# A change to a kernel

A Trainium2 kernel in raw Bass. Each change is traced through the code before it is run; then its result is given, and at the end why.

## The inputs

From the reference program:

~~~python
D_MODEL = 1024
BATCH = 1
SEQ = 256
DEPTH = 2
CHUNK = 64
N_MIXERS = 2
HEAD_SIZE = 64
N_HEADS = D_MODEL // HEAD_SIZE
D_FF = 4 * D_MODEL
CONV_WIDTH = 3
D_DECAY_LORA = 64
D_AAA_LORA = 64
D_MV_LORA = 32
D_GATE_LORA = 160
N_CONV_LAYERS = (DEPTH + 1) // 2
N_RWKV_LAYERS = DEPTH // 2
N_VRES = max(N_RWKV_LAYERS - 1, 0)
N_MOD = 6
NORM_EPS = 1e-6
GN_EPS = 64e-5
Q_BLOCK = 128
HEAD_DIM = 64
A_HEADS = D_MODEL // HEAD_DIM
A_KV_HEADS = 4
IDX_HEADS = 8
IDX_DIM = 64
TOPK_MAX = 256
B_HEADS = D_MODEL // HEAD_DIM
D_FF_2 = 4 * D_MODEL
ROPE_THETA = 10000.0
EPS = 1e-6
N_A = DEPTH // 2
N_B = DEPTH - N_A
A_Q = A_HEADS * HEAD_DIM
A_KV = A_KV_HEADS * HEAD_DIM
A_QI = IDX_HEADS * IDX_DIM
A_IN = A_Q + 2 * A_KV + A_QI + IDX_DIM + IDX_HEADS
A_SPLITS = [A_Q, A_Q + A_KV, A_Q + 2 * A_KV, A_Q + 2 * A_KV + A_QI, A_Q + 2 * A_KV + A_QI + IDX_DIM]
B_QK = B_HEADS * HEAD_DIM
B_KV_IN = 2 * B_QK + B_HEADS
_drawn_inputs = setup_inputs
def setup_inputs(seed=0):
    out = dict(first_inputs(seed))
    for name, value in second_inputs(seed + 1).items():
        if name != "x":
            out[name + "_2"] = value
    return out
def setup_inputs(seed=0):
    import zlib
    import numpy as np
    out = dict(_drawn_inputs(seed))
    spreads = {}
    factors = {'rw_w1': 6.603,
     'rw_w2': 5.769,
     'rw_a0': 2.797,
     'rw_a1': 3.127,
     'rw_a2': 2.884,
     'rw_ln_w': 2.964,
     'rw_ln_b': 4.306,
     'g_kv_2': 29.45,
     'g_attn_b_2': 28.976,
     'g_mlp_2': 4.816,
     'g_final_2': 30.468}
    for name, (base, spread) in spreads.items():
        noise = np.random.default_rng([zlib.crc32(name.encode()), seed]).standard_normal(out[name].shape)
        drawn = base * np.exp(spread * noise) if base else spread * noise
        out[name] = __import__('jax').numpy.asarray(drawn.astype(out[name].dtype))
    for name, factor in factors.items():
        out[name] = (out[name] * factor).astype(out[name].dtype)
    return out
~~~

## The kernel

This version passes the check below. Parts that the changes do not touch are left out, as marked.

~~~python
import itertools
from contextlib import ExitStack
import concourse.bass as bass
import numpy as np
from concourse import mybir
ALU = mybir.AluOpType
ACT = mybir.ActivationFunctionType
F32 = mybir.dt.float32
F32R = mybir.dt.float32r
AX_X = mybir.AxisListType.X
P = 128
SEQ = 256
# ... lines 13 to 19 left out
PAIRS = HEADS // 2
SLOTS = PAIRS // 2
CHUNK = 64
CHUNKS = SEQ // CHUNK
# ... lines 24 to 52 left out
def constant_table():
# ... lines 54 to 81 left out
    tok = np.arange(QT)[None, :, None] * P + i[:, None, None]
# ... lines 83 to 86 left out
def build(nc, A, out):
    with ExitStack() as ctx:
# ... lines 89 to 137 left out
        def c_(name):
            lo, hi = CONST_COLS[name]
            i = max(i for i in range(3) if CONST_AT[i] <= lo)
            return const[i][:, lo - CONST_AT[i]:hi - CONST_AT[i]]
        ident, mean_w, ones_w, head_ones, head_mean, rot_w = (c_(n) for n in ("ident", "mean", "ones", "head_ones", "head_mean", "rot"))
        level_t = c_("level_t").rearrange("p (j q) -> p j q", j=6)
# ... lines 144 to 189 left out
        PACKED = [P, 2, CHUNKS, CHUNK]
        DOUBLE = [P, 2, CHUNKS, 2 * CHUNK]
# ... lines 192 to 202 left out
        v_tok, inv_t, bk_tok = [], [], []
# ... lines 204 to 207 left out
        nb_t, nk_t = ([pair_new(f"{n}{i}", DOUBLE) for i in range(2)] for n in ("nb_t", "nk_t"))
# ... lines 209 to 213 left out
        n_m = [scratch_new(f"n_m{i}", PACKED) for i in range(2)]
# ... lines 215 to 218 left out
        t1 = at("t1", PACKED, rstd_off)
# ... lines 220 to 250 left out
        acc_all = ctx.enter_context(nc.psum_tensor("acc", [P, 2, 2, 2, SEQ], F32))
        acc = [acc_all[:, i % 2, i // 2, :, :] for i in range(4)]
        un_pair = ctx.enter_context(nc.psum_tensor("un", [P, 2, 2, SEQ], F32))
        side_pair = ctx.enter_context(nc.psum_tensor("side", [P, 2, 2, SEQ], F32))
        un = [un_pair[:, i, :, :] for i in range(2)]
# ... lines 256 to 270 left out
        def flat(b):
            return b[:, :, :].rearrange("p a s -> p (a s)")
        def bank4(b):
            return b[:, :, :].rearrange("p a s -> p (a s)").rearrange("p (c q) -> p c q", c=CHUNKS)
# ... lines 275 to 306 left out
        U_RWV = add_dense(A["rw_w_rkv"][0, 2], D)
# ... lines 308 to 332 left out
        BESIDE_SLOT = (U_RWV + 2, U_RWV + 3)
# ... lines 334 to 341 left out
        SLOT_SET = (2, 0, 1, 0)
# ... lines 343 to 374 left out
        hi_made, lo_made, unit_done, un_free = (sem(n) for n in ("hi_made", "lo_made", "unit_done", "un_free"))
# ... lines 376 to 445 left out
        for n, step in enumerate(wkv_prepare):
# ... lines 447 to 452 left out
        def late(m, j):
            return joined(m, j)[:, :, 1, :]
        def wkv_steps(slot):
            for step, j, q in WKV_STEPS:
                chain_step = step in ("rhs", "u", "sy")
                if 0 <= slot - chain_step < SLOTS:
                    yield step, slot - chain_step, j, q
# ... lines 460 to 467 left out
        def pair_banks(b, p):
            if b == 0 and p == 1:
                return acc[2], acc[3]
            return (acc[0], acc[1]) if p < (PAIRS_BESIDE if b else A_BESIDE) else (un[0], un[1])
        four_banks = (acc[3], acc[2], acc[3], un[0])
        def two_pairs(b, at_=0):
            return flat(b)[:, at_:at_ + P].rearrange("p (q s) -> p q s", q=2)
        def half_bank(b, at_):
            return flat(b)[:, 2 * P * at_:2 * P * (at_ + 1)].rearrange("p (c q) -> p c q", c=CHUNKS)
# ... lines 477 to 483 left out
        def _(sp):
            def load_unit(u):
                if u >= NSTAGE:
                    sp.wait_ge(lo_made, 2 * (u - NSTAGE + 1))
                if u == BESIDE_SLOT[0] + NSTAGE:
                    sp.wait_ge(sem("y_done"), CHUNKS)
                if u == BESIDE_SLOT[1] + NSTAGE:
# ... lines 491 to 560 left out
        g_done, v_done, gk_done, tok_done, tok_out, inv_ready, lak_ready, chain_input = (
            sem(n) for n in ("g_done", "v_done", "gk_done", "tok_done", "tok_out", "inv_ready", "lak_ready", "chain_input"))
# ... lines 563 to 578 left out
        def _(pool):
# ... lines 580 to 582 left out
            def link(ins):
                count[0] += 1
                ins.then_inc(chain, 1)
                pool.wait_ge(chain, count[0])
# ... lines 587 to 607 left out
            def build_ar(s):
                if s == 2:
                    pool.wait_ge(lo_made, 2 * (BESIDE_SLOT[1] + 1))
# ... lines 611 to 615 left out
                G.tensor_tensor(m[:, :, 1:CHUNK], nkk[:, :, 1:CHUNK], wc[:, :, 0:CHUNK - 1], ALU.mult)
                link(G.tensor_tensor(m[:, :, CHUNK:2 * CHUNK], in_chunks(rw_r[:, t, :]), wc, ALU.mult))
# ... lines 618 to 634 left out
                G.tensor_tensor(rw_v[:, t, :], rw_v[:, t, :], g_wkv[:, t, :], ALU.mult).then_inc(bonus_gated, 1)
            def group_add(j):
                pool.wait_ge(scaled, j + 1)
                pool.wait_ge(bonus_gated, j + 1)
                t = slice(*GN_GROUPS[j])
                G.tensor_tensor(rw_k[:, t, :], rw_k[:, t, :], rw_v[:, t, :], ALU.add).then_inc(group_done, 1)
            pool.wait_ge(const_mid_in, 16)
            for s in range(SLOTS):
# ... lines 643 to 656 stand in the diff
                if s >= 2:
                    group_gate(s - 2)
                    group_add(s - 2)
                gate_products(s)
            group_weigh(2)
            group_gate(2)
            group_gate(3)
            group_add(2)
# ... lines 665 to 667 left out
            for r in range(N_ROPE):
# ... lines 669 to 674 left out
                if r in (ROPE_K, ROPE_Q, ROPE_Q + 1):
                    u = U_QA + 1 + r - ROPE_K
                    pool.wait_ge(rope_done, r + 1)
                    pool.wait_ge(lo_made, 2 * u)
                    for s in range(2):
# ... lines 680 to 682 left out
                        ins.then_inc(lo_made, 1)
# ... lines 684 to 692 left out
        def _(act):
            A_ = nc.scalar.activation
            def split_half(u, s):
# ... lines 696 to 703 left out
                if u == U_F:
                    A_(four_of(w_hi[u % 2], half), four_times(stage[u % NSTAGE], half), ACT.Copy).then_inc(hi_made, 1)
                    return
                A_(w_hi[u % 2][:, half, 0:n], stage[u % NSTAGE][:, half, 0:n], ACT.Copy).then_inc(hi_made, 1)
# ... lines 708 to 712 left out
            def link(ins):
                count[0] += 1
                ins.then_inc(chain, 1)
                act.wait_ge(chain, count[0])
# ... lines 717 to 735 left out
            def scale_high(n, a):
                if n in TURNED:
                    act.wait_ge(rms_ready, QT * n + a + 1)
                    A_(x_piece(xs_of(n), a, 1), x_piece(x, a, 1), ACT.Copy, scale=rms[:, a:a + 1]).then_inc(xs_high_made, 1)
# ... lines 740 to 777 left out
            def tiles_high(n, tiles, dst, gain_):
                for t in tiles:
# ... lines 780 to 782 left out
                    elif dst is z_hi:
                        act.wait_ge(h_lo_made, H_BASE[n] + h_lows(n, t if t < 4 else t + 2))
                    A_(dst[:, t, :], raw_tile(t), ACT.Copy, scale=gain_[:, t:t + 1]).then_inc(h_hi_made, 1)
# ... lines 786 to 813 left out
            def norm_split(n, gain_, shift, later=None, between=None):
                base = H_BASE[n]
                for t in range(KT):
# ... lines 817 to 824 left out
                    A_(h_hi[:, t, :], tmp[:, t, :], ACT.Copy).then_inc(h_hi_made, 1)
                if later is not None:
                    split(later)
            def row_copy(r, low, high):
                act.wait_ge(row_done, r + 1)
                A_(gate_rows[r][:, 0:HALF], flat(low), ACT.Copy)
                A_(gate_rows[r][:, HALF:D], flat(high), ACT.Copy).then_inc(row_out, 1)
            def z_split(zc, j):
                act.wait_ge(zf_ready, zf_count(zc))
                A_(z_hi[:, 2 * j:2 * j + 2, :], zf[zc % 2][:], ACT.Copy).then_inc(z_hi_made, 1)
            def evac(u, v, dst, scale=1.0):
                act.wait_ge(unit_done, u + 1)
                A_(dst, un[v % 2][:], ACT.Copy, scale=scale).then_inc(un_free, 1)
            def mlp(m, n_next, gain_next=None):
                u, v, zc = U_MLP[m], V_MLP[m], Z_MLP[m]
                for g in range(GROUPS):
                    for j in range(UPD):
                        uu = u + 2 * UPD * g + j
                        if m == 0:
                            act.wait_ge(unit_done, uu + 1)
                            A_(relu_b[j % 2][:], un[(v + j) % 2][:], ACT.Relu).then_inc(relu_ready, 1)
                        else:
                            act.wait_ge(unit_done, uu + 1)
                            A_(up_sum[j % 2][:], up_pair[j % 2][:, :, 1, :], ACT.Copy).then_inc(low_copied, 1)
# ... lines 849 to 859 left out
                        if g == 0 and m >= 2:
# ... lines 861 to 864 left out
                            elif j == 2:
# ... lines 866 to 871 left out
                    elif n_next in DEFERRED:
# ... lines 873 to 875 left out
            def copy_set(i):
# ... lines 877 to 885 left out
                A_(ada_row[i % 2][:], ada_sums(i)[:, i % 2, :], ACT.Copy).then_inc(ada_copied, 1)
# ... lines 887 to 894 left out
            for j in range(12):
# ... lines 896 to 902 left out
                if j == 9:
                    row_copy(0, acc[0], acc[1])
# ... lines 905 to 908 left out
            def mix_split(m):
                act.wait_ge(mix_ready, m + 1)
                A_(mix_dst[m // KT][:, m % KT, :], mixf[:, m % 4, :], ACT.Copy).then_inc(mix_hi, 1)
# ... lines 912 to 918 left out
            def wkv_build(s):
                if s:
                    act.wait_ge(built, s)
                t = slice(2 * s, 2 * s + 2)
                A_(w_cum[:], rw_c[:, t, :], ACT.Exp, scale=-DECAY).then_inc(exp_ready, 1)
                A_(w_inv[:], rw_c[:, t, :], ACT.Exp, scale=DECAY).then_inc(exp_ready, 1)
            def lora1_outs():
                act.wait_ge(lora1_done, 1)
                A_(lora_tok[:, :, 0:RD], side_row[:, :, 0:RD], ACT.Tanh).then_inc(lora1_out, 1)
                A_(lora_tok[:, :, RD:P], side_row[:, :, RD:P], ACT.Copy).then_inc(lora1_out, 1)
# ... lines 929 to 931 left out
            def lora1_turned_out():
                act.wait_ge(lora1_turned, 1)
                A_(lora_h[:, 0:2, :], stat_ps[:, :, :], ACT.Copy).then_inc(lora1_out, 1)
                A_(lora_h[:, 2, :], misc[:, 0, :], ACT.Copy).then_inc(lora1_out, 1)
            def lora2_outs(half):
                for n in range(4):
# ... lines 938 to 940 left out
                    A_(rw_a[:, t, :], acc[n // 2][:, n % 2, :], ACT.Sigmoid, bias=vecT[:, VEC_A0 + t:VEC_A0 + t + 1]).then_inc(lora2_out, 1)
                    A_(rw_c[:, t, :], acc[2 + n // 2][:, n % 2, :], ACT.Sigmoid, bias=vecT[:, VEC_W0 + t:VEC_W0 + t + 1]).then_inc(lora2_out, 1)
# ... lines 943 to 953 left out
            for j in range(8):
# ... lines 955 to 973 left out
                if j == 7:
# ... lines 975 to 977 left out
                    wkv_build(0)
                    inverse_norms(1)
            evac(U_RWV, V_RKV + 8, rw_v[:, 0:2, :])
            for k in range(4):
                act.wait_ge(lora2_done, 4 + k + 1)
                A_(g_wkv[:, 2 * k:2 * k + 2, :], acc[k][:], ACT.Copy).then_inc(lora2_out, 1)
            split(U_RWV + 2)
            evac(U_RWV + 1, V_RKV + 9, rw_v[:, 2:4, :])
            chunk_ends = rw_c[:].rearrange("p (t two) (c s) -> p two t c s", two=2, c=CHUNKS)[:, :, :, :, CHUNK - 1]
# ... lines 987 to 990 left out
            def cross_operands(s, half):
                if half == 0:
                    act.wait_ge(built, s + 1)
                    if s == 0:
                        act.wait_ge(lo_made, 2 * (BESIDE_SLOT[1] + 1))
                    if s >= 2:
                        act.wait_ge(y_done, CHUNKS * (s - 1))
                A_(ar_crossed[s][HEAD[1 - half]], ar[SLOT_AR[s]][HEAD[half], 1, :, :], ACT.Copy).then_inc(chain_input, 1)
            def value_evac(j, bank):
                act.wait_ge(unit_done, U_RWV + j + 1)
                act.wait_ge(sem("rw_ready"), 2)
                A_(rw_v[:, 2 * j:2 * j + 2, :], bank[:], ACT.Copy).then_inc(un_free, 1)
            def beside_steps(slot, n):
# ... lines 1004 to 1014 left out
                if slot < SLOTS and n in CROSSED_AT[min(slot, 1)]:
                    cross_operands(slot, CROSSED_AT[min(slot, 1)].index(n))
            def rw_split(j):
# ... lines 1018 to 1021 left out
                act.wait_ge(y_done, CHUNKS * (SLOTS - 1 if j < 2 else SLOTS))
                A_(z_hi[:, 2 * j:2 * j + 2, :], rw_k[:, 2 * j:2 * j + 2, :], ACT.Copy).then_inc(z_hi_made, 1)
            def group_step(step, j):
                t = slice(*GN_GROUPS[j])
                if step == "high":
                    rw_split(j)
                elif step == "square":
                    act.wait_ge(y_out, CHUNKS * (j + 1))
                    A_(rw_kk[:, t, :], y_wkv[:, t, :], ACT.Square).then_inc(ycsq_ready, 1)
                elif step == "ln":
                    act.wait_ge(gn_var_done, j + 1)
                    link(A_(rw_kk[:, t, :], gn_bank[:, :, :], ACT.Ln, bias=eps_group))
                elif step == "exp":
                    link(A_(rw_kk[:, t, :], rw_kk[:, t, :], ACT.Exp, scale=-0.5))
                elif step == "square_root":
                    A_(rw_r[:, t, :], rw_kk[:, t, :], ACT.Square).then_inc(gv_root, 1)
                else:
                    act.wait_ge(bonus_ready, j + 1)
                    for t in (2 * j, 2 * j + 1):
                        ins = A_(rw_v[:, t, :], rw_v[:, t, :], ACT.Identity, bias=vecT[:, VEC_LNB + t:VEC_LNB + t + 1])
                    ins.then_inc(bonus_shifted, 1)
# ... lines 1043 to 1054 stand in the diff
                            A_(late(x_crossed[to, q, :, :].rearrange("p c s -> p (c s)"), j),
                               late(inv_t[SLOT_SET[s]][rows, q, 2:4, :].rearrange("p c s -> p (c s)"), j), ACT.Copy)
                        act.wait_ge(t1_done, 10 * s + 2 * (j - 1) + q + 1)
                        A_(t1[:, q, :, :].rearrange("p (k c) s -> p k (c s)", k=2), level_banks(q, 0), ACT.Copy).then_inc(t1_out, 1)
                    elif step == "t1":
                        act.wait_ge(t1_done, 10 * s + 2 * (j - 1) + q + 1)
                        A_(t1[:, q, :, :], half_bank(acc[q], 0), ACT.Copy).then_inc(t1_out, 1)
# ... lines 1062 to 1067 stand in the diff
                    elif step == "u":
                        if 0 < j < CHUNKS - 1:
                            act.wait_ge(state_ready, (CHUNKS - 1) * s + j)
                            for m in range(2):
                                ins = A_(state_kept[:, m, :], state[(j - 1) % 2][:, m, :], ACT.Copy, scale=w_end[:, 2 * s + m, j:j + 1])
                            ins.then_inc(kept_ready, 1)
                        act.wait_ge(u_done, CHUNKS * s + j + 1)
                        A_(wkv_u[:], two_pairs(stat_ps, P), ACT.Copy).then_inc(u_out, 1)
# ... lines 1076 to 1101 left out
            def pair_scale(b, p):
                act.wait_ge(sum_ready, b + p + 1)
                for o in range(2):
                    m = pair_probs[p % 2][:, o, QUERY[0]]
                    ins = A_(m, m, ACT.Copy, scale=pair_stat[p % 2][:, 2, 0, o:o + 1])
                ins.then_inc(p0_ready, 1)
            def pair_turned_out(b, p):
# ... lines 1109 to 1111 left out
                for o in range(2):
                    ins = A_(pair_turned[:, o, :, :], flat((stat_ps, misc)[o])[:, 0:3 * P].rearrange("p (c q) -> p c q", c=3), ACT.Copy)
                ins.then_inc(pt_out, 1)
            def four_high(b, j):
                act.wait_ge(pv_done, b + 2 * j + 2)
                A_(z_hi[:, 2 * j:2 * j + 2, :], four_banks[j][:], ACT.Copy).then_inc(z_hi_made, 1)
            def rope_load(u, v, r, n, scale=1.0):
# ... lines 1119 to 1121 left out
                A_(rope_in[r % 2][:, 0:n, :], un[v % 2][:, 0:n, :], ACT.Copy, scale=scale).then_inc(un_free, 1)
            rope_load(U_KI, V_A, ROPE_KI, 1)
            split(U_KI + 2)
            for j in range(2):
                rope_load(U_QI + j, V_A + 1 + j, ROPE_QI + j, 2)
                if j == 1:
                    act.wait_ge(rope_done, ROPE_KI + 1)
                    A_(ki_fm[HD:P, 0, :], ki_fm[0:HD, 0, :], ACT.Copy).then_inc(ki_copied, 1)
                split(U_QI + j + 2)
            rope_load(U_KA, V_A + 3, ROPE_K, 2)
            def score_relus(qt):
                act.wait_ge(score_done, qt + 1)
                for n in range(IDX_HEADS // 2):
# ... lines 1135 to 1137 left out
                    A_(score_r[n % 2][:, :, 0:KEYS[qt]], acc[n][:, :, 0:KEYS[qt]], ACT.Relu).then_inc(score_relu, 1)
# ... lines 1139 to 1143 left out
            for a in range(QT):
                ins = A_(vA_tok[:, a, :], un[(V_A + 4) % 2][:, a, :], ACT.Copy, scale=rms_both[:, a:a + 1])
# ... lines 1146 to 1153 left out
            for o, src in enumerate(HEAD):
                for to in HEAD:
                    A_(by_tile[to, :, o, :], kA_fm[src, :, :], ACT.Copy).then_inc(kdup_ready, 1)
# ... lines 1157 to 1189 left out
            A_(root_row, flat(acc[0])[:, 0:SEQ], ACT.Copy).then_inc(root_row_out, 1)
# ... lines 1191 to 1195 left out
            def value_out(m):
# ... lines 1197 to 1200 left out
                for a in range(QT):
                    ins = A_(vB_tok[:, a, UC * j:UC * (j + 1)], un[(V_B + m) % 2][:, a, :], ACT.Copy, scale=rms[:, a:a + 1])
                ins.then_inc(un_free, 1)
            for m in range(1, B_BESIDE - 1):
                split(U_F + m + 2)
                if m in (3, 4):
                    for r in range(4):
                        act.wait_ge(f_bcast, m - 2)
                        A_(cum_k[:, 8 * (m - 3) + 2 * r:8 * (m - 3) + 2 * r + 2, :], acc[r][:], ACT.Copy).then_inc(cumk_ready, 1)
# ... lines 1210 to 1236 left out
        def _(dve):
# ... lines 1238 to 1240 left out
            def link(ins):
                count[0] += 1
                ins.then_inc(chain, 1)
                dve.wait_ge(chain, count[0])
            def split_half(u, s):
# ... lines 1246 to 1250 left out
                if u == U_F:
                    V.tensor_tensor(four_of(w_lo[u % 2], half), four_times(stage[u % NSTAGE], half), four_of(w_hi[u % 2], half).bitcast(F32),
                                    ALU.subtract).then_inc(lo_made, 1)
                    return
                V.tensor_tensor(w_lo[u % 2][:, half, 0:n], stage[u % NSTAGE][:, half, 0:n], w_hi[u % 2][:, half, 0:n].bitcast(F32),
                                ALU.subtract).then_inc(lo_made, 1)
# ... lines 1257 to 1466 left out
            V.tensor_copy(vecT[:], flat(un[0])[:, 0:N_VEC]).then_inc(un_free, 1)
# ... lines 1468 to 1512 left out
            for j in range(12):
# ... lines 1514 to 1516 left out
                else:
# ... lines 1518 to 1521 left out
                    V.tensor_tensor(u_pad[:, t0:t0 + 2, 2:PADT], un[(V_CONV + j) % 2][:], tmp[:, t0:t0 + 2, :], ALU.mult).then_inc(un_free, 1)
# ... lines 1523 to 1591 left out
            for j in range(8):
# ... lines 1593 to 1603 left out
                if j == 5:
                    dve.wait_ge(lora2_out, 16)
                    dve.wait_ge(const_mid_in, 16)
                    for t in range(KT):
                        ins = V.tensor_tensor_scan(rw_c[:, t, :], c_("resets"), rw_c[:, t, :], 0.0, ALU.mult, ALU.add)
                    ins.then_inc(cum_ready, 1)
                if j == 6:
                    for k in range(4):
                        dve.wait_ge(ss_done, k + 1)
                        V.tensor_scalar(tmp[:, 2 * k:2 * k + 2, :], acc[k][:], 1e-24, None, ALU.max).then_inc(ss_ready, 1)
# ... lines 1614 to 1622 left out
            V.tensor_tensor(first_ar[:, :, 1:CHUNK], nkk[:, :, 1:CHUNK], wc[:, :, 0:CHUNK - 1], ALU.mult)
            link(V.tensor_tensor(first_ar[:, :, CHUNK:2 * CHUNK], by_chunk(rw_r[:, 0:2, :]), wc, ALU.mult))
# ... lines 1625 to 1627 left out
            dve.wait_ge(lo_made, 2 * (BESIDE_SLOT[0] + 1))
# ... lines 1629 to 1639 left out
            bc4 = lambda m, n: m.unsqueeze(1).to_broadcast([P, n, m.shape[-1]])
            in_line = lambda m: m.rearrange("p c s -> p (c s)")
# ... lines 1642 to 1645 left out
            def group_step(step, j):
                t = slice(*GN_GROUPS[j])
                s, r = rw_a[:, t, :], rw_kk[:, t, :]
                if step == "low":
                    rw_split(j)
                elif step == "bonus":
                    dve.wait_ge(bonus_done, j + 1)
                    V.tensor_tensor(rw_v[:, t, :], bonus_bank[:, :, :], rw_v[:, t, :], ALU.mult).then_inc(bonus_ready, 1)
                elif step == "add_eps":
                    dve.wait_ge(gv_root, j + 1)
                    V.scalar_tensor_tensor(out=s, in0=gn_bank[:, :, :], scalar=GN_EPS, in1=rw_r[:, t, :], op0=ALU.add, op1=ALU.mult).then_inc(eps_added, 1)
                elif step == "root":
# ... lines 1658 to 1662 left out
            def keep_y(s, c):
                dve.wait_ge(y_done, CHUNKS * s + c + 1)
                cols = slice(CHUNK * c, CHUNK * (c + 1))
                V.tensor_copy(y_wkv[:, 2 * s, cols], two_pairs(misc, P)[:, 0, :])
                for rows, to in zip(HEAD, HEAD[::-1]):
                    ins = V.tensor_copy(y_wkv[to, 2 * s + 1, cols], two_pairs(misc, P)[rows, 1, :])
                ins.then_inc(y_out, 1)
            for slot in range(SLOTS + 1):
                for n, (step, s, j, q) in enumerate(wkv_steps(slot)):
# ... lines 1672 to 1697 stand in the diff
                            k = (CHUNKS - 1) * s + c
                            if c:
                                dve.wait_ge(kept_ready, (CHUNKS - 2) * s + c)
                            dve.wait_ge(s_done, k + 1)
                            for m in range(2):
                                last, new_s = w_end[:, 2 * s + m, c:c + 1], two_pairs(misc)[:, m, :]
                                if c == 0:
# ... lines 1705 to 1711 left out
                    elif step == "u" and j:
# ... lines 1713 to 1731 left out
            def rope(r, n, dst, bank=misc):
                dve.wait_ge(rot_done, r + 1)
                link(V.tensor_tensor(dst, bank[:, 0:n, :], bc4(sin_root, n), ALU.mult))
                dve.wait_ge(cos_done, r + 1)
                V.tensor_tensor(dst, dst, rope_c[:, 0:n, :], ALU.add).then_inc(rope_done, 1)
            def pair_sums(b, p):
# ... lines 1738 to 1740 left out
                for o in range(2):
                    y, lg = flat(pair_banks(b, p)[o]), pair_logit[p % 2][:, o, :]
# ... lines 1743 to 1796 left out
            V.tensor_tensor(sin_root, c_("sin"), flat(acc[0])[:, 0:SEQ], ALU.mult)
            V.tensor_tensor(cos_root, c_("cos"), flat(acc[0])[:, 0:SEQ], ALU.mult).then_inc(tables_made, 1)
# ... lines 1799 to 1813 left out
            def rope_query(j):
                rope(ROPE_Q + j, 2, q_fm[:, 2 * j:2 * j + 2, :], un[(V_A + 5 + j) % 2])
# ... lines 1816 to 1821 left out
            for p in range(PAIRS):
# ... lines 1823 to 1837 left out
                if p == 2:
                    dve.wait_ge(lo_made, 2 * (U_QA + 4))
# ... lines 1840 to 1851 left out
            V.tensor_tensor(f_z[:], un[V_B % 2][:, 0, :], root_row, ALU.mult).then_inc(un_free, 1)
# ... lines 1853 to 1863 left out
            def query_key_out(m):
                dve.wait_ge(unit_done, U_F + m + 1)
                dve.wait_ge(un_free, freed(V_B + m - 1))
                y, r = un[(V_B + m) % 2][:], bc4(root_row, 2)
# ... lines 1868 to 1901 left out
        def _(pe):
# ... lines 1903 to 1910 left out
            def unit(u, bank, xs, ready=None, tokens=False, first=True, last=True, kts=range(KT)):
                xh, xl = xs
                wh, wl = w_hi[u % 2], w_lo[u % 2]
                for kt in kts:
                    if kt % (KT // 2) == 0:
                        pe.wait_ge(lo_made, 2 * u + kt // (KT // 2) + 1)
# ... lines 1917 to 1928 left out
            def up_unit(u, pair, ready=None):
                wh, wl = w_hi[u % 2], w_lo[u % 2]
                for kt in range(KT):
                    if kt % (KT // 2) == 0:
                        pe.wait_ge(lo_made, 2 * u + kt // (KT // 2) + 1)
# ... lines 1934 to 1942 left out
            def wide_unit(u, j, ready=None, first=True, last=True, blocks=range(QT), rows=range(KT // 2)):
                h, k = j // 2, j % 2
                wh, wl = w_hi_wide[u % 2], w_lo_wide[u % 2]
                for a in blocks:
                    y, q = flat(acc[2 * h + a]), slice(P * a, P * a + P)
                    for i in rows:
                        kt = KT // 2 * k + i
                        if a == 0:
                            if i % 2 == 0:
                                pe.wait_ge(lo_made, 2 * u + i // 2 + 1)
# ... lines 1953 to 2070 left out
            def mlp(m, n):
                u, v, zc = U_MLP[m], V_MLP[m], Z_MLP[m]
                for g in range(GROUPS):
                    for j in range(UPD):
                        ready = h_ready(n) if g == 0 and j == 0 else None
                        if m == 0:
                            free_bank(v + UPD * g + j)
                            unit(u + 2 * UPD * g + j, un[(v + j) % 2], (h_hi, h_lo), ready)
# ... lines 2079 to 2099 left out
            flat0 = flat(un[0])
# ... lines 2101 to 2108 left out
            unread(un[(V_CONV + 1) % 2], 5)
            for j in range(12):
                free_bank(V_CONV + j)
                unit(U_CONV_IN + j, un[(V_CONV + j) % 2], (h_hi, h_lo), h_ready(N_CONV) if j == 0 else None)
                ada_piece(S_CONV + j)
                if j == 9:
                    pe.wait_ge(ada_added, 3)
                    row_of_columns(0, mods[0][:, 16:24], acc[0], acc[1])
# ... lines 2117 to 2148 left out
            def lora2_products(half):
# ... lines 2150 to 2154 left out
                for n in range(4):
                    t = 4 * half + n
                    MM(acc[n // 2][:, n % 2, :], lora_a2[RD:RD + RA, P * t:P * t + P], lora_h[RD:RD + RA, 0, :], start=True, stop=True)
                    ins = MM(acc[2 + n // 2][:, n % 2, :], lora_w2[0:RD, P * t:P * t + P], lora_h[0:RD, 0, :], start=True, stop=True)
# ... lines 2159 to 2166 left out
            for j in range(10):
# ... lines 2168 to 2170 left out
                unit(U_RWK + j, un[(V_RKV + j) % 2], ((h_hi, h_lo), (z_hi, z_lo), (h_hi, h_lo))[j // 4],
# ... lines 2172 to 2176 left out
                if j == 6:
                    pe.wait_ge(lora2_out, 16)
                    pe.wait_ge(const_mid_in, 16)
                    for k in range(4):
                        pe.wait_ge(kksq_ready, k + 1)
                        for m in range(2):
                            ins = MM(acc[k][:, m, :], head_ones, tmp[:, 2 * k + m, :], start=True, stop=True)
                        ins.then_inc(ss_done, 1)
                if j == 8:
                    for t in range(KT):
                        if t % 2 == 0:
                            pe.wait_ge(ss_ready, t // 2 + 1)
                        MM(acc[t // 2][:, t % 2, :], lora_g2a[:, P * t:P * t + P], lora_h[:, 1, :], start=(t % 2 == 0), stop=False, skip_group_check=True)
                    for t in (0, 2, 4, 6, 1, 3, 5, 7):
                        rows = slice(32 * (t // 2), 32 * (t // 2) + 32)
                        ins = MM(acc[t // 2][:, t % 2, :], lora_g2b[rows, t % 2, :], lora_h[rows, 2, :], start=False, stop=True, skip_group_check=True)
# ... lines 2193 to 2205 left out
            def group_step(step, j):
                if step == "bonus":
                    if j < 2:
                        pe.wait_ge(tok_out, 4 * (j + 2) + 4)
# ... lines 2210 to 2215 left out
                if j < 2:
                    pe.wait_ge(tok_out, 4 * (j + 2) + 3)
# ... lines 2218 to 2228 left out
            def by_head(out_, lhs, rhs, start=True, stop=True, cross=False):
                for rows, to in zip(HEAD, HEAD[::-1] if cross else HEAD):
                    ins = MM(out_[to], lhs[rows], rhs[rows], start=start, stop=stop, skip_group_check=True)
                return ins
            def last_of_y(i, c):
                for m in range(2):
                    ins = by_head(two_pairs(misc, P)[:, m, :], wkv_u[:, m, :], nb_t[i][:, m, c, CHUNK:2 * CHUNK], start=False)
                ins.then_inc(y_done, 1)
            for slot in range(SLOTS + 1):
                for n, (step, s, j, q) in enumerate(wkv_steps(slot)):
                    i, k_, r_ = s % 2, SLOT_SET[s], SLOT_AR[s]
                    if step in ("gram", "tok", "t1", "dx"):
                        xt, xn = inv_t[k_][:, q, :, :], inv_x[:, q, :, :]
                    if step == "gram":
                        if q == 0:
                            pe.wait_ge(built, s + 1)
                            pe.wait_ge(const_mid_in, 16)
                            pe.wait_ge(tok_out, 4 * s)
                            if s == SLOTS - 1:
# ... lines 2248 to 2250 left out
                            for c in range(CHUNKS):
                                for m in range(2):
                                    ins = by_head(half_bank(un[m], 1)[:, c, :], v[:, m, c, :], eye_centered, cross=m == 1)
                            ins.then_inc(v_done, 1)
                            if s:
                                pe.wait_ge(inv_ready, 12 * s)
                            for c in range(CHUNKS):
                                for m in range(2):
                                    ins = by_head(bank4(acc[m])[:, c, :], b_fm[:, m, c, :], ar[r_][:, m, c, :], cross=m == 1)
                            ins.then_inc(g_done, 1)
                        else:
                            for c in range(CHUNKS):
                                for m in range(2):
                                    ins = by_head(bank4(acc[2 + m])[:, c, :], k_fm[:, m, c, :], ar[r_][:, m, c, :], cross=m == 1)
                            ins.then_inc(gk_done, 1)
                    elif step == "tok":
                        if q == 0:
                            pe.wait_ge(tok_out, 4 * s + 2)
                        for c in range(CHUNKS):
                            for m in range(2):
                                ins = by_head(half_bank(un[m], q)[:, c, :], (b_fm, k_fm)[q][:, m, c, :], eye, cross=m == 1)
                        if q:
# ... lines 2273 to 2278 stand in the diff
                        if j in CROSSED_LEVELS:
                            for c in range(2):
                                for k in range(2):
                                    ins = by_head(level_bank(q, k, 0)[:, c, :], level_n[:, 2 * k + c, :], xn[:, 2 * k + c, :], cross=k == 1)
                        else:
                            for c in range(CHUNKS):
# ... lines 2285 to 2292 stand in the diff
                                for k, x_of in enumerate((xt[:, c, :], x_crossed[:, q, c, :])):
# ... lines 2294 to 2300 stand in the diff
                        before = state[(c - 1) % 2]
                        ar_of = (ar[r_][:, 0, c, :], ar_crossed[s][:, c, :])
                        rhs_, u_, s_, y_ = two_pairs(stat_ps), two_pairs(stat_ps, P), two_pairs(misc), two_pairs(misc, P)
                        if step == "rhs":
# ... lines 2305 to 2311 stand in the diff
                            if c:
                                pe.wait_ge(state_ready, (CHUNKS - 1) * s + c)
                                if c == 1:
                                    pe.wait_ge(chain_input, 3 + 2 * s + 2)
                                for m in range(2):
                                    ins = by_head(rhs_[:, m, :], ar_of[m][:, 0:CHUNK], before[:, m, :], start=False)
                            ins.then_inc(rhs_done, 1)
                            if c:
                                last_of_y(i, c - 1)
                        elif step == "u":
                            pe.wait_ge(rhs_out, k + 1)
                            for m in range(2):
                                ins = by_head(u_[:, m, :], inv_t[k_][:, m, c, :], wkv_rhs[:, m, :])
                            ins.then_inc(u_done, 1)
                        else:
                            if k:
                                pe.wait_ge(y_out, k)
                            if c < CHUNKS - 1:
                                for m in range(2):
                                    by_head(s_[:, m, :], bk_tok[k_][:, m, 1, c, :], v_tok[k_][:, m, c, :], start=(m == 0), stop=False)
                            for m in range(2):
                                by_head(y_[:, m, :], v_tok[k_][:, m, c, :], nk_t[i][:, m, c, CHUNK:2 * CHUNK],
                                        start=(m == 0 and c == CHUNKS - 1), stop=False)
                                if c:
                                    by_head(y_[:, m, :], before[:, m, :], ar_of[m][:, CHUNK:2 * CHUNK], start=False, stop=False)
                            pe.wait_ge(u_out, k + 1)
                            if c < CHUNKS - 1:
                                for m in range(2):
                                    ins = by_head(s_[:, m, :], bk_tok[k_][:, m, 0, c, :], wkv_u[:, m, :], start=False)
# ... lines 2341 to 2347 left out
                    if slot == SLOTS:
# ... lines 2349 to 2359 left out
            unread(un[V_MLP[1] % 2], 2)
# ... lines 2361 to 2368 left out
            def pair_products(b, p, q_, k_):
                if p and (b or p > 1):
                    pe.wait_ge(logits_read, b + p)
                for qt in range(QT):
                    for o, rows in enumerate(HEAD):
                        ins = MM(flat(pair_banks(b, p)[o])[:, QUERY[qt]], q_[rows, P * qt:P * qt + P], k_[rows, 0:KEYS[qt]], start=True, stop=True)
                ins.then_inc(qk_done, 1)
            def pair_turns(b, p):
# ... lines 2377 to 2380 left out
                for o in range(2):
                    for n in range(PACK // P):
                        ins = nc.tensor.transpose(flat((stat_ps, misc)[o])[:, P * n:P * n + P], pair_probs[p % 2][:, o, P * n:P * n + P], ident)
# ... lines 2384 to 2399 left out
            def a_unit(k, tokens=False):
# ... lines 2401 to 2403 left out
                unit(U_KI + k, un[(V_A + k) % 2], h_tiles, tokens=tokens)
            def index_scores(qt):
# ... lines 2406 to 2410 left out
                for h in range(IDX_HEADS):
                    lo = HD * (h % 2)
                    ins = MM(acc[2 * (h // 4) + h % 2][:, h // 2 % 2, 0:KEYS[qt]], qi_fm[lo:lo + HD, h // 2, P * qt:P * qt + P],
                             ki_fm[lo:lo + HD, 0, 0:KEYS[qt]], start=True, stop=True)
                ins.then_inc(score_done, 1)
            def a_half(k, n, tokens=False):
# ... lines 2417 to 2420 left out
                unit(U_KI + k, un[(V_A + k) % 2], h_tiles, tokens=tokens, kts=HALVES[n])
            def rot_query(j):
                v = V_A + 5 + j
                pe.wait_ge(un_free, freed(v))
                MM(un[v % 2][:], rot_w, rope_in[(ROPE_Q + j) % 2][:], start=True, stop=True).then_inc(rot_done, 1)
# ... lines 2426 to 2430 left out
            pe.wait_ge(lo_made, 2 * U_KI + 2)
            wh, wl = w_hi[U_KI % 2], w_lo[U_KI % 2]
            bank = un[V_A % 2]
# ... lines 2434 to 2521 left out
            pe.wait_ge(lo_made, 2 * U_F + 2)
# ... lines 2523 to 2590 left out
~~~

## The check

Each version is built for the chip and then run in the instruction-level simulator with its race detector on. The run must end, and the outputs must be finite and agree with the reference within bounds. A version can fail by a data race, a semaphore race, a deadlock, NaN or inf, wrong values, a read of memory that it has not written, or a refusal by the build. The simulator fills memory that was never written with NaN and refuses most reads of bytes that still belong to an earlier tile. The race detector takes semaphore waits and drains, with what follows from them, as order. Queue order serves between TensorE's matmuls and transposes, except in the row-tile case below; on another engine it does not order a compute instruction's write after an earlier compute instruction's read, whatever the distance. It also counts as data races, when nothing orders them, two engines on one PSUM bank and 32-partition quadrant, reads included; two matmuls from different row tiles of one tiling mode into one bank and quadrant; and two Pool instructions in which different Q7 cores both read or both write the same 16 partitions, the cores being counted from each operand's start partition. A wait on an engine's compute instruction covers its earlier compute instructions. Most reads of SBUF or PSUM bytes last written under another tensor's name are refused, padding included.

## Change 1, to the kernel above

~~~diff
--- before.py
+++ after.py
@@ -643,14 +643,14 @@
                 for j in WKV_LEVELS[1:]:
                     for q in range(2):
                         if j == 2:
-                            pool.wait_ge(inv_ready, 12 * s + q + 1)
+                            pool.wait_ge(tok_out, 4 * s + 2)
                         else:
                             pool.wait_ge(t1_done, 10 * s + 2 * (j - 3) + q + 1)
                         G.tensor_tensor(n_m[(j - 1) % 2][:, q, :, :], nb_t[s % 2][:, q, :, 0:CHUNK],
                                         level_t[:, j, :].unsqueeze(1).to_broadcast([P, CHUNKS, CHUNK]), ALU.mult).then_inc(nm_ready, 1)
-                    if j == (2 if s else 4) and s + 1 < SLOTS:
+                    if j == (3 if s else 4) and s + 1 < SLOTS:
                         build_bk(s + 1)
-                    if j == (3 if s else 5) and s + 1 < SLOTS:
+                    if j == (4 if s else 5) and s + 1 < SLOTS:
                         build_ar(s + 1)
                     if j == 4 and s >= 2:
                         group_weigh(s - 2)
@@ -1043,12 +1043,15 @@
             for slot in range(SLOTS + 1):
                 for n, (step, s, j, q) in enumerate(wkv_steps(slot)):
                     if step == "gram":
-                        act.wait_ge(v_done, s + 1)
-                        act.wait_ge(lo_made, 2 * (BESIDE_SLOT[0] + 1))
-                        A_(v_tok[SLOT_SET[s]][:, q, :, :], half_bank(un[q], 1), ACT.Copy).then_inc(tok_out, 1)
-                    elif step == "tok":
-                        if q == 1 and s + 1 < SLOTS:
-                            wkv_build(s + 1)
+                        if q == 0:
+                            act.wait_ge(v_done, s + 1)
+                            act.wait_ge(lo_made, 2 * (BESIDE_SLOT[0] + 1))
+                            for m in range(2):
+                                A_(v_tok[SLOT_SET[s]][:, m, :, :], half_bank(un[m], 1), ACT.Copy)
+                            act.wait_ge(g_done, s + 1)
+                        else:
+                            act.wait_ge(lak_ready, 3 * s + 1)
+                        A_(nb_t[s % 2][:, 1 - q, :, 0:CHUNK], bank4(acc[1 - q])[:, :, 0:CHUNK], ACT.Copy).then_inc(tok_out, 1)
                     elif step == "t1" and j in CROSSED_LEVELS:
                         act.wait_ge(inv_ready, 12 * s + 2 * (j - 1) + q + 1)
                         for rows, to in zip(HEAD, HEAD[::-1]):
@@ -1062,6 +1065,8 @@
                         if j == 1:
                             act.wait_ge(tok_done, s + 1)
                             A_(bk_tok[SLOT_SET[s]][:, q, :, :, :].rearrange("p b c s -> p (b c s)"), flat(un[q]), ACT.Copy).then_inc(tok_out, 1)
+                            if q == 1 and s + 1 < SLOTS:
+                                wkv_build(s + 1)
                     elif step == "rhs":
                         act.wait_ge(rhs_done, CHUNKS * s + j + 1)
                         A_(wkv_rhs[:], two_pairs(stat_ps), ACT.Copy).then_inc(rhs_out, 1)
@@ -1672,26 +1677,34 @@
                     xt, xn = inv_t[SLOT_SET[s]][:, q, :, :], inv_x[:, q, :, :]
                     if step == "gram":
                         dve.wait_ge(g_done, s + 1)
+                        if q:
+                            dve.wait_ge(tok_out, 4 * s + 1)
                         raw_n = acc[q][:, :, :].rearrange("p a s -> p (a s)").rearrange("p (c q) -> p c q", c=CHUNKS)
                         V.tensor_tensor(xt, raw_n[:, :, 0:CHUNK], bc4(level_t[:, 0, :], CHUNKS), ALU.mult)
-                        link(V.tensor_tensor(n_m[0][:, q, :, :], raw_n[:, :, 0:CHUNK], bc4(level_t[:, 1, :], CHUNKS), ALU.mult))
+                        ins = V.tensor_tensor(n_m[0][:, q, :, :], raw_n[:, :, 0:CHUNK], bc4(level_t[:, 1, :], CHUNKS), ALU.mult)
+                        if q == 0:
+                            ins.then_inc(lak_ready, 1)
+                            dve.wait_ge(lak_ready, 3 * s + 1)
+                        else:
+                            link(ins)
                         V.tensor_tensor(xt, xt, bc4(eye, CHUNKS), ALU.add)
-                        link(V.tensor_tensor(nb_t[s % 2][:, q, :, :], raw_n, bc4(c_("masks"), CHUNKS), ALU.mult))
+                        dve.wait_ge(tok_out, 4 * s + 2)
+                        link(V.tensor_tensor(nb_t[s % 2][:, q, :, CHUNK:2 * CHUNK], raw_n[:, :, CHUNK:2 * CHUNK], bc4(c_("masks")[:, CHUNK:2 * CHUNK], CHUNKS), ALU.mult))
                         V.transpose(in_line(xn), in_line(xt)).then_inc(inv_ready, 1)
-                    elif step == "tok":
-                        dve.wait_ge(gk_done, s + 1)
-                        V.tensor_tensor(nk_t[s % 2][:, q, :, :], bank4(acc[2 + q]), bc4(c_("masks"), CHUNKS), ALU.mult).then_inc(lak_ready, 1)
                     elif step == "dx":
                         dve.wait_ge(dx_done, 10 * s + 2 * (j - 1) + q + 1)
                         if j in CROSSED_LEVELS:
                             x_, dx = late_by_bank(xt.rearrange("p (k c) s -> p k (c s)", k=2), j), late_by_bank(level_banks(q, 1), j)
                         else:
-                            x_, dx = late(in_line(xt), j), late(flat(acc[2 + q])[:, 2 * P:4 * P], j)
+                            x_, dx = late(in_line(xt), j), late(flat(acc[q])[:, 2 * P:4 * P], j)
                         ins = V.tensor_tensor(x_, dx, x_, ALU.add)
                         if j < WKV_LEVELS[-1]:
                             link(ins)
                             ins = V.transpose(in_line(xn), in_line(xt))
                         ins.then_inc(inv_ready, 1)
+                        if j == 1:
+                            dve.wait_ge(gk_done, s + 1)
+                            V.tensor_tensor(nk_t[s % 2][:, q, :, :], bank4(acc[2 + q]), bc4(c_("masks"), CHUNKS), ALU.mult).then_inc(lak_ready, 1)
                     elif step == "sy":
                         c = j
                         if c < CHUNKS - 1:
@@ -2273,6 +2286,8 @@
                             ins.then_inc(tok_done, 1)
                     elif step == "t1":
                         pe.wait_ge(inv_ready, 12 * s + 2 * (j - 1) + q + 1)
+                        if j == 2:
+                            pe.wait_ge(lak_ready, 3 * s + q + 2)
                         if j > 1:
                             pe.wait_ge(nm_ready, 8 * s + 2 * (j - 2) + q + 1)
                         level_n = n_m[(j - 1) % 2][:, q, :, :]
@@ -2285,8 +2300,6 @@
                                 ins = by_head(half_bank(acc[q], 0)[:, c, :], level_n[:, c, :], xn[:, c, :])
                         ins.then_inc(t1_done, 1)
                     elif step == "dx":
-                        if j == 1:
-                            pe.wait_ge(lak_ready, 2 * s + q + 1)
                         pe.wait_ge(t1_out, 10 * s + 2 * (j - 1) + q + 1)
                         if j in CROSSED_LEVELS:
                             for c in range(2):
@@ -2294,7 +2307,7 @@
                                     ins = by_head(late(level_bank(q, k, 1)[:, c, :], j), t1[:, q, 2 * k + c, :], late(x_of, j), cross=k == 1)
                         else:
                             for c in range(CHUNKS):
-                                ins = by_head(late(half_bank(acc[2 + q], 1)[:, c, :], j), t1[:, q, c, :], late(xt[:, c, :], j))
+                                ins = by_head(late(half_bank(acc[q], 1)[:, c, :], j), t1[:, q, c, :], late(xt[:, c, :], j))
                         ins.then_inc(dx_done, 1)
                     else:
                         c, k = j, CHUNKS * s + j
@@ -2305,7 +2318,7 @@
                             if c == 0:
                                 pe.wait_ge(inv_ready, 12 * s + 12)
                                 pe.wait_ge(tok_out, 4 * s + 4)
-                                pe.wait_ge(lak_ready, 2 * s + 2)
+                                pe.wait_ge(lak_ready, 3 * s + 3)
                                 pe.wait_ge(un_free, freed(V_RKV + 11))
                             for m in range(2):
                                 ins = by_head(rhs_[:, m, :], nk_t[i][:, m, c, 0:CHUNK], v_tok[k_][:, m, c, :], start=(m == 0), stop=(c == 0))
~~~

### Trace

1. Hunks in order.
- Pool: the j=2 wait becomes `tok_out, 4*s+2`; for s>=1 `build_bk` and `build_ar` move one level later.
- ACT gram: q=0 copies both v_tok halves and raw acc[1] into nb_t[:,1,:,0:64]; q=1 copies raw acc[0] into nb_t[:,0,:,0:64]; each trip increments tok_out.
- ACT: `wkv_build(s+1)` moves from tok to t1, j=1, q=1.
- DVE gram: new tok_out waits, a lak_ready increment at q=0, and nb_t only in columns 64:128. nk_t moves to dx j=1. Non-crossed dx is read from acc[q].
- PE: the lak_ready wait moves to t1 j=2 as 3s+q+2, dx goes to acc[q] half 1, rhs waits 3s+3.

2. Counts of tok_out. Per slot ACT gives gram q=0 (4s+1), gram q=1 (4s+2), then bk_tok q=0 and q=1 (4s+3, 4s+4). That is still four. For s=0: 1,2,3,4; s=2: 9..12; s=3: 13..16. The printed PE waits 4s, 4s+2, 4s+4 and 4(j+2)+3 or +4 keep their meaning. The v_tok copies carry no increment, but the later ACT increment covers them.

3. Counts of lak_ready. DVE alone increments: gram q=0 gives 3s+1, dx j=1 gives 3s+2 and 3s+3. s=0: 1,2,3; s=1: 4,5,6; s=3: 10,11,12. PE at t1 j=2 waits 3s+2 and 3s+3; rhs c=0 waits 3s+3; ACT waits 3s+1. All agree. No printed wait keeps the old factor 2.

4. Do ACT and DVE meet in acc[0] or acc[1]? After g_done s+1 DVE reads acc[0] twice, while ACT reads acc[1]. ACT touches acc[0] only after lak_ready 3s+1, attached to the second DVE read, which covers the first. DVE returns to acc[0] only after `dve.wait_ge(tok_out, 4 * s + 2)`. At q=1 DVE reads acc[1] after tok_out 4s+1, the end of ACT's acc[1] read. Each pair has a semaphore. PE is meanwhile filling acc[2] and acc[3], other banks.

5. Is the removed link at q=0 a lost order? `V.tensor_tensor(xt, xt, eye)` reads the xt just written. The wait on lak_ready 3s+1 on the next DVE instruction replaces it. At q=1 `link(ins)` remains. The final link before V.transpose covers the eye add.

6. Circular wait at gram? DVE q=0 needs tok_out 4s+2, thus ACT q=1, which needs lak_ready 3s+1, issued by DVE before its wait. ACT q=0 needs v_done and g_done, both issued by PE in its q=0 branch. For s>=1 PE needs inv_ready 12s first, from the previous slot. No cycle there. WKV_STEPS and `beside_steps` are left out: an intervening ACT step needing a later DVE step would close a cycle. A chain rhs or u at c=0 there needs only PE and earlier DVE work. This stays an unseen risk.

7. PE overwriting gram data. t1 j=1 writes acc[q] half 0 after inv_ready 12s+q+1. That increment follows DVE's read of acc[q], and DVE had waited tok_out 4s+2, so ACT's reads are finished too. For q=0, PE writes acc[0] while DVE may read acc[1]: distinct banks.

8. dx in acc[q] half 1. PE waits t1_out before writing, so ACT has left the bank; DVE waits dx_done; the next t1 in acc[q] waits inv_ready of level j, given after DVE's add. One bank now alternates PE, ACT, PE, DVE, with a wait at each change. start=True clears bits over the whole bank, as the Trainium skill's PSUM page says, but clears no data, and nothing accumulates here. Half 0 has been copied anyway. Writer and reader both name `acc[q]` columns 256:512.

9. Row tiles. gram puts acc[1] crossed (row tile 0 to partitions 64:128), while t1 puts it straight. Could two row tiles meet in a quadrant? inv_ready stands between, descending from g_done. dx and t1 are both straight. For acc[3], crossed gk precedes any level write, ordered by gk_done, the nk_t read and lak_ready.

10. Does anything write acc[2+q] before nk_t is read? j=1 is non-crossed, since the bk_tok code with `if j == 1` stands in the non-crossed ACT branch. So t1 and dx at j=1 stay in acc[q]. Crossed levels begin at j=2 or later, where t1 waits 3s+q+2. That level_bank(q,k) is acc[q+2k] is suggested by acc's layout `acc_all[:, i % 2, i // 2]`; its definition is left out. Next slot's gk waits inv_ready 12(s+1), and PE has passed both lak waits by then.

11. nk_t later: its reader, rhs, waits 3s+3; sy follows in queue order. DVE waits gk_done s+1, which PE issued at gram q=1. No cycle: dx j=1 needs only t1_out. A non-crossed j=2 would still be fine.

12. nb_t left half unmasked. Its only printed reader is Pool, which multiplies by level_t[:, j]. PE reads only CHUNK:2*CHUNK, in last_of_y and sy. Would the missing mask alter a value? DVE already forms n_m[0] from raw_n times level 1 with no mask, so a level mask alone gave the right matrix there. Levels 2 to 5 come from the same table; its lines 54 to 81 are left out. If they lie inside the strict triangle with the same sign, the result is unchanged.

13. Pool at j=2. nb_t left of both q is written by tok_out 4s+2. DVE writes columns 64:128 at that time, disjoint bytes. n_m[1] was last read by t1 j=4 of slot s-1; tok_out 4s+2 follows g_done s+1, and PE matmuls complete in program order, so the read is done. nb_t[s%2] at s=2: Pool's s=0 reads fed PE through nm_ready, before g_done 3. Closed.

14. Moved builds. For s=1 and s=2, build_bk(s+1) now follows t1_done 10s+2, stronger than inv_ready 12s+2. ACT's wkv_build(s+1) waits built s+1, already needed by gram, and comes after tok_done and t1_done at j=1. Pool needs none of its later work for those. For s=0 build_bk stays at j=4, and n_m for j=2,3 is issued first. build_bk's body is left out. PE's n_m waits from j=4 may stall until the build ends, without a cycle: wkv_build needs nothing from level 4.

15. un banks. ACT reads un[0] and un[1] in gram q=0; PE tok rewrites them after tok_out 4s+2. v_tok set 0 at s=3 was used by s=1's chain in slot 2; v_done 4 follows it in PE order. v_tok at s=0 keeps its lo_made wait. nb_t's first ACT write follows that same wait plus g_done, hence built 1.

16. Legality. ACT reads PSUM and writes SBUF; Pool touches no PSUM; the matched shapes are [P,4,64]. No new allocation is made.

17. The riskiest new access is ACT's read of acc[0] between DVE's reads; lak_ready 3s+1 and tok_out 4s+2 close it on both sides. Remaining doubt lies in the unseen step order and the level table. No fault follows from the printed lines, so the forecast is a pass.

Verdict before the run: it passes the check (chance of passing: 82 in 100).

### Result

The version passed the check. It also gave the right result on a Trainium2 chip.

## Why change 1 passed

A near version failed with a data race:

~~~text
PsumBankConflict: PSUM bank conflict (core 0): DVE READ(acc) and the earlier Activation READ(acc) both use PSUM bank 0, partitions 0-31, and nothing orders them: the earlier instruction is Activation instruction #311 and engine DVE is only synchronized with Activation instructions through #305.
Prior Instruction I-1572 : ACT Activation wait:S[g_done]>=1 out=[dt.float32@nb_t0_133_set:[[1024, 128], [128, 4], [1, 64]]] in=[dt.float32@acc_set:[[2048, 128], [128, 4], [1, 64]], 0, 1, 0] func=ActivationFunctionType.Copy  update:S[tok_out]++1
[cut]
~~~

From that version to this one (the hunks that bear on the fault; 3 others are left out):

~~~diff
--- before.py
+++ after.py
@@ -1050,5 +1050,7 @@
                                 A_(v_tok[SLOT_SET[s]][:, m, :, :], half_bank(un[m], 1), ACT.Copy)
                             act.wait_ge(g_done, s + 1)
-                        A_(nb_t[s % 2][:, q, :, 0:CHUNK], bank4(acc[q])[:, :, 0:CHUNK], ACT.Copy).then_inc(tok_out, 1)
+                        else:
+                            act.wait_ge(lak_ready, 3 * s + 1)
+                        A_(nb_t[s % 2][:, 1 - q, :, 0:CHUNK], bank4(acc[1 - q])[:, :, 0:CHUNK], ACT.Copy).then_inc(tok_out, 1)
                     elif step == "t1" and j in CROSSED_LEVELS:
                         act.wait_ge(inv_ready, 12 * s + 2 * (j - 1) + q + 1)
@@ -1676,8 +1678,16 @@
                     if step == "gram":
                         dve.wait_ge(g_done, s + 1)
+                        if q:
+                            dve.wait_ge(tok_out, 4 * s + 1)
                         raw_n = acc[q][:, :, :].rearrange("p a s -> p (a s)").rearrange("p (c q) -> p c q", c=CHUNKS)
                         V.tensor_tensor(xt, raw_n[:, :, 0:CHUNK], bc4(level_t[:, 0, :], CHUNKS), ALU.mult)
-                        link(V.tensor_tensor(n_m[0][:, q, :, :], raw_n[:, :, 0:CHUNK], bc4(level_t[:, 1, :], CHUNKS), ALU.mult))
+                        ins = V.tensor_tensor(n_m[0][:, q, :, :], raw_n[:, :, 0:CHUNK], bc4(level_t[:, 1, :], CHUNKS), ALU.mult)
+                        if q == 0:
+                            ins.then_inc(lak_ready, 1)
+                            dve.wait_ge(lak_ready, 3 * s + 1)
+                        else:
+                            link(ins)
                         V.tensor_tensor(xt, xt, bc4(eye, CHUNKS), ALU.add)
+                        dve.wait_ge(tok_out, 4 * s + 2)
                         link(V.tensor_tensor(nb_t[s % 2][:, q, :, CHUNK:2 * CHUNK], raw_n[:, :, CHUNK:2 * CHUNK], bc4(c_("masks")[:, CHUNK:2 * CHUNK], CHUNKS), ALU.mult))
                         V.transpose(in_line(xn), in_line(xt)).then_inc(inv_ready, 1)
~~~

The easiest place to break is the gram step, where ScalarE and VectorE both read the raw products in `acc`. The rule comes from the message and from the Trainium skill's PSUM page: two engines on one bank and 32-partition quadrant need an order, even when both only read.

The near version had ACT copy `acc[q]` straight after `act.wait_ge(g_done, s + 1)`. VectorE reads `acc[0]` after the same `g_done`. The message shows that ACT copy: `wait:S[g_done]>=1`, output `nb_t0`, bank 0. The VectorE side is not named; it is likely one of the gram reads of `raw_n` at q=0.

This version makes ACT take `acc[1 - q]`. At q=0 it reads `acc[1]` while VectorE reads `acc[0]`. ACT reaches `acc[0]` only after `act.wait_ge(lak_ready, 3 * s + 1)`, which the `n_m[0]` product raises. VectorE enters `acc[1]` after `dve.wait_ge(tok_out, 4 * s + 1)` and returns to `acc[0]` for the `nb_t` product after `dve.wait_ge(tok_out, 4 * s + 2)`. At s=0 these are 1, 1 and 2; at s=3 they are 10, 13 and 14.

The trace in hindsight. The forecast was right. Step 4 decided it, and step 17 names the same access and waits.

Step 9, "dx and t1 are both straight": true only of non-crossed levels; crossed ones use `cross=k == 1`.

Step 12, PE reads nb_t "in last_of_y and sy": the printed `sy` matmuls read `nk_t`; the only printed PE read of `nb_t` is in `last_of_y`.

Step 14, "from j=4 may stall", said of s=0: Pool issues the j=4 `n_m` before `build_bk(1)`, so only j=5 stands behind it.

Steps 6, 10, 12 and 14 rested on left-out lines: step order, `level_bank`, the level table, the build body. The pass settles the doubts about deadlock and values.

To carry over. When a copy of a PSUM bank moves to a second engine while the first still reads that bank, check that a semaphore orders every pair of reads at each handover, in both directions.
